# A change to a kernel

A Trainium2 kernel in Tile. Each change is traced through the code before it is run; then its result is given, and at the end why.

## The inputs

From the reference program:

~~~python
D_MODEL = 1024
BATCH = 1
SEQ = 256
DEPTH = 1
D_MIX = D_MODEL
D_CONV = D_MIX // 2
CONV_GROUPS = 8
D_GLA = D_MIX - D_CONV
GLA_HEADS = 4
HEAD_V = D_GLA // GLA_HEADS
HEAD_K = HEAD_V // 2
D_GLA_K = GLA_HEADS * HEAD_K
GATE_RANK = 16
GATE_NORMALIZER = 16.0
CHUNK = 64
D_FF = 2816
CONV_WIDTH = 3
EPS = 1e-6
SPLIT_SIZES = (D_CONV, D_CONV, D_CONV,
               D_GLA_K, D_GLA_K, D_GLA, D_GLA,
               GATE_RANK, GATE_RANK)
D_IN = sum(SPLIT_SIZES)
QBLK = 128
P_DIM = 256
MLA_HEADS = 8
Q_LORA = 256
KV_LORA = 128
NOPE_D = 64
ROPE_D = 32
V_D = 64
ROPE_THETA = 10000.0
ML_HEADS = 4
ML_HD = 128
ML_W = ML_HEADS * ML_HD
CONV_K = 4
MIX_W = MLA_HEADS * V_D + ML_W
IN_W = Q_LORA + KV_LORA + ROPE_D + ML_W + ML_W + ML_HEADS + ML_HEADS
N_GROUPS = 4
EXPERTS_PER_GROUP = 8
N_EXPERTS = N_GROUPS * EXPERTS_PER_GROUP
TOP_K = 2
D_EXPERT = 256
MOE_BLK = 128
_drawn_inputs = setup_inputs
def setup_inputs(seed=0):
    out = dict(first_inputs(seed))
    for name, value in second_inputs(seed + 1).items():
        if name != "x":
            out[name + "_2"] = value
    return out
def setup_inputs(seed=0):
    import zlib
    import numpy as np
    out = dict(_drawn_inputs(seed))
    spreads = {}
    factors = {'gate_bias_fwd': 2.871,
     'gate_bias_bwd': 2.804,
     'q_norm_g_2': 8.0,
     'kv_norm_g_2': 7.984,
     'conv_b_2': 3.882,
     'b_igate_2': 64.0,
     'mh_norm_g_2': 13.791,
     'ml_skip_2': 24.863,
     'b_router_group_2': 64.0,
     'b_router_expert_2': 42.057,
     'norm_ple_g_2': 64.0,
     'norm_ffn_g_2': 6.189}
    for name, (base, spread) in spreads.items():
        noise = np.random.default_rng([zlib.crc32(name.encode()), seed]).standard_normal(out[name].shape)
        drawn = base * np.exp(spread * noise) if base else spread * noise
        out[name] = jnp.asarray(drawn.astype(out[name].dtype))
    for name, factor in factors.items():
        out[name] = (out[name] * factor).astype(out[name].dtype)
    return out
~~~

## The kernel

This version passes the check below. Parts that the changes do not touch are left out, as marked.

~~~python
import itertools
import math
from contextlib import ExitStack
import numpy as np
import concourse.bass as bass
import concourse.tile as tile
from concourse import mybir
FT = mybir.dt.float32
FR = mybir.dt.float32r
BF = mybir.dt.bfloat16
I32 = mybir.dt.int32
U32 = mybir.dt.uint32
AF = mybir.ActivationFunctionType
OP = mybir.AluOpType
AX = mybir.AxisListType
PSUM = bass.MemoryType.PSUM
T = 256
D = 1024
KT = 8
FF = 22
EPS = 1e-6
QUADS = (4, 6, 8, 10, 12, 14)
BLOCKS = [(4, 6), (0, 1), (2, 3), (8, 10), (12, 14)]
UNITS = [g for b in BLOCKS for g in b]
SPARE = 6
AFTER = UNITS[UNITS.index(SPARE) + 1]
COLS = {}
def _col_layout():
    at = 0
# ... lines 30 to 36 stand in the diff
NCOL = _col_layout()
WARM = 10
class Act:
    SETS = {AF.Exp: "natural_log_exp_and_others", AF.Ln: "natural_log_exp_and_others", AF.Silu: "silu_and_others",
            AF.Tanh: "silu_and_others", AF.Sin: "silu_and_others"}
# ... lines 42 to 44 left out
        self.now, self.users, self.load, self.block = None, [], None, None
# ... lines 46 to 48 left out
    def table(self, name):
        b = self.tc.nc.cur_bb
        if b is not self.block:
# ... lines 52 to 57 left out
    def activation(self, out, in_, func, **kw):
        name = self.SETS.get(func)
        if name:
            self.table(name)
        i = self.eng.activation(out, in_, func, **kw)
        if name:
            if self.load is not None:
                self.order(i.ins, self.load)
            self.users.append(i.ins)
        return i
class Kern:
    def __init__(self, ctx, tc, I, out, dump=None):
        self.ctx, self.tc, self.I, self.out, self.dump = ctx, tc, I, out, dump
        self.keep = None
        self.nc = tc.nc
        self.V, self.A, self.PE, self.SP, self.G = self.nc.vector, Act(tc), self.nc.tensor, self.nc.sync, self.nc.gpsimd
    def col(self, name, i=0, rows=slice(None)):
        at, n = COLS[name]
        return self.cols[rows, at + i:at + i + 1]
    def split(self, hl, src, scale=None, eng=None):
        h, l = hl if isinstance(hl, tuple) else (hl[:, 0], hl[:, 1])
        if scale is None:
            a = self.A.activation(h, src, AF.Copy)
            v = (eng or self.V).tensor_tensor(l, src, h.bitcast(FT), op=OP.subtract)
        else:
            a = self.A.activation(h, src, AF.Copy, scale=scale)
            v = self.V.scalar_tensor_tensor(l, src, scale, h.bitcast(FT), op0=OP.mult, op1=OP.subtract)
# ... lines 85 to 87 left out
    def mm3(self, ps, wH, wL, xH, xL, first, last):
        self.mm(ps, wH, xH, first, False)
        self.mm(ps, wH, xL, False, False)
        self.mm(ps, wL, xH, False, last)
    def mm(self, ps, lhsT, rhs, first=True, last=True):
        return self.kept(self.PE.matmul(ps, lhsT, rhs, start=first, stop=last, skip_group_check=True))
    def warm(self, n, ps=None):
        ps = ps or self.bank()
# ... lines 96 to 98 left out
    def kept(self, i):
        if self.keep:
            if self.keep is not True:
                self.A.order(i.ins, self.keep.ins)
            self.keep = i
        return i
    def rsqrt(self, out, src):
        self.A.activation(out, src, AF.Ln, bias=self.epsc[:, 0:1])
        self.A.activation(out, out, AF.Exp, scale=-0.5)
    def acc(self, name="acc"):
        return self.pp.tile([128, 512], FT, name=name, tag="acc", bufs=4)
    def bank(self, name="mm"):
        return self.pp.tile([128, 512], FT, name=name, tag="mm", bufs=4)
# ... lines 112 to 132 left out
    def _prep(self, eng=None):
        u = self.n_prep
        pg, i = self.where[u]
        while pg not in self.raw_t:
# ... lines 137 to 153 left out
    def pump(self, after=(), most=4, eng=None, ahead=3):
# ... lines 155 to 161 left out
        bank = bank or self.bank
        ps = [bank(), bank()]
# ... lines 164 to 179 left out
    def rows_product(self, acc, hls, acts, first, last):
        for b in range(4):
            for i, (hl, a) in enumerate(zip(hls, acts)):
                for s in range(2):
                    ms = slice((2 * b + s) * 128, (2 * b + s + 1) * 128)
                    self.mm3(acc[b][:, s * T:(s + 1) * T], hl[:, 0, ms], hl[:, 1, ms], a[:, 0], a[:, 1],
                             first and i == 0 and s == 0, last and i == len(hls) - 1)
    def run(self):
        tc, ctx = self.tc, self.ctx
        self.const = ctx.enter_context(tc.tile_pool(name="const", bufs=1))
# ... lines 190 to 199 left out
        self.lp = ctx.enter_context(tc.tile_pool(name="long", bufs=1, reuse_waits="tile"))
        with tc.tile_pool(name="b1", bufs=1) as self.b1:
# ... lines 202 to 212 left out
    def consts(self):
        V, G, c = self.V, self.G, self.const
        jp = self.bm.tile([128, 128], I32, name="jp")
        G.iota(jp, pattern=[[1, 128]], base=0, channel_multiplier=-1)
        self.ident = c.tile([128, 128], FT, name="ident")
        V.tensor_scalar(self.ident, jp, 0, None, op0=OP.is_equal)
        self.ident1 = self.bm.tile([128, 128], FT, name="ident1")
        V.tensor_scalar(self.ident1, self.ident, 1.0, None, op0=OP.add)
        self.upper = self.bm.tile([128, 128], I32, name="upper")
# ... lines 222 to 230 stand in the diff
        I, b1, c, bm = self.I, self.b1, self.const, self.bm
        mm, mm3, col = self.mm, self.mm3, self.col
        self.cols = c.tile([128, NCOL], FT, name="cols")
        xT = self.xT = c.tile([128, KT, T], FT, name="xT", tag="c8")
        self.onb = c.tile([128, 128], BF, name="onb")
# ... lines 236 to 242 left out
        A.dma_start(self.cols, I["cols"])
        self._load()
        SP.dma_start(*self.first_page[0])
        SP.dma_start(lr_raw, I["w_lr"])
        SP.dma_start(*self.first_page[1])
        for j in range(1, 4):
            if j == 2:
                SP.dma_start(*self.first_page[2])
# ... lines 251 to 257 stand in the diff
        G.memset(self.epsc[:, 1:2], 1.0)
        xHL = self.two("xHL", [128, KT, T])
        sq = b1.tile([128, KT, T], FT, name="sq", tag="w8", bufs=3)
        lrw = bm.tile([128, 2, KT, 32], FR, name="lrw")
        self.split(lrw, lr_raw)
        for kt in range(KT):
            self.split((xHL[0][:, kt], xHL[1][:, kt]), xT[:, kt], col("g_mix", kt))
# ... lines 265 to 277 left out
        rb_b2 = rb[:, None, :].to_broadcast([128, 2, T])
        rb2_b2 = rb2[:, None, :].to_broadcast([128, 2, T])
# ... lines 280 to 293 left out
        V.scalar_tensor_tensor(q, pq, 0.125, rb_b2, op0=OP.mult, op1=OP.mult)
        V.tensor_tensor(k, pk, rb_b2, op=OP.mult)
        V.tensor_tensor(rb2, rb, rb, op=OP.mult)
# ... lines 297 to 305 left out
        for s in range(4):
            src = ppre[s // 2][:, (s % 2) * T:(s % 2 + 1) * T]
            A.activation(e[:, s], src, AF.Abs, bias=col("gate_bias", s))
            V.tensor_scalar(mn[:, s], src, col("gate_bias", s), 0.0, op0=OP.add, op1=OP.min)
        A.activation(e, e, AF.Exp, scale=-1.0)
        A.activation(e, e, AF.Ln, bias=self.epsc[:, 1:2])
# ... lines 312 to 324 left out
        A.activation(en, cmf, AF.Exp, scale=-1.0 / 16)
        A.activation(ep, cmf, AF.Exp, scale=1.0 / 16)
        A.activation(fac, fac, AF.Exp, scale=1.0 / 16)
# ... lines 328 to 349 left out
        for g, pg in enumerate(self.strips()):
            V.tensor_tensor(sgo[:, 2 * g:2 * g + 2], pg, rb_b2, op=OP.mult)
        ps = [[self.acc() for r in range(2)] for d in range(2)]
        at = bm.tile([128, 2, 2, 2, 128], FT, name="at")
# ... lines 354 to 360 left out
        pt = self.bank()
# ... lines 362 to 403 left out
        V.tensor_tensor(gcr, pc, rb2_b2, op=OP.mult)
        V.tensor_tensor(u0, pv_, gcr, op=OP.mult)
# ... lines 406 to 432 left out
        V.tensor_tensor(gcr, pc, rb2_b2, op=OP.mult)
        pv_, pb = self.strips()
        V.tensor_tensor(u1, pv_, gcr, op=OP.mult)
# ... lines 436 to 438 left out
        acc = [self.acc() for _ in range(4)]
# ... lines 440 to 452 left out
    def boundary(self, acc, xT, g_post, g_next, xHL, fill):
        V, A, b1, mm, col = self.V, self.A, self.b1, self.mm, self.col
        sq = b1.tile([128, KT, T], FT, name="sqy", tag="w8", bufs=3)
        y = b1.tile([128, KT, T], FT, name="yg", tag="w8", bufs=3)
        ps = self.bank()
# ... lines 458 to 472 left out
        before = {}
        def seq(eng, i):
            if eng in before:
                A.order(i.ins, before[eng].ins)
            before[eng] = i
# ... lines 478 to 517 left out
        ps = self.bank()
        before = self.last_mm
        self.A.order(self.mm(ps[:, 0:T], self.onesD, self.sq[:, 0]).ins, before.ins)
        self.rsqrt(out, ps[:, 0:T])
    def feed_forward(self):
        V, A, b1, col, tc = self.V, self.A, self.b1, self.col, self.tc
# ... lines 524 to 528 left out
        acc = [self.acc() for _ in range(4)]
        NG = FF // 2
        aHL = {}
        for n in range(NG + 1):
            for m in {NG - 2: (NG - 2, NG - 1), NG - 1: (), NG: ()}.get(n, (n,)):
                pg = self.strips()
# ... lines 535 to 578 left out
    def consts2(self, ff, done):
        V, A, G, SP, c, b2c, I, col = self.V, self.A, self.G, self.SP, self.const, self.b2c, self.I, self.col
        def memset(out, value):
            A.order(G.memset(out, value).ins, self.folded.ins)
        self.w_m = b2c.tile([128, 3, 4, 128], FT, name="w_m")
        SP.dma_start(self.w_m, I["w_m"])
        self.wr = c.tile([128, KT, 36], FT, name="wr")
# ... lines 586 to 588 left out
        at = COLS["g_moe"][0]
# ... lines 590 to 598 left out
        V.tensor_scalar(ang[r], ang[r], col("rope", 0, r), None, op0=OP.mult)
        V.tensor_scalar(kk[r], ang[r], 1.0 / (2 * math.pi), col("rope", 1, r), op0=OP.mult, op1=OP.add)
        V.tensor_scalar(kk[r], kk[r], 12582912.0, None, op0=OP.add)
# ... lines 602 to 604 left out
        V.tensor_scalar(ang[r], ang[r], col("rope", 2, r), 3.1415925, op0=OP.add, op1=OP.min)
        V.tensor_scalar(ang[r], ang[r], -3.1415925, None, op0=OP.max)
        A.activation(cs[r], ang[r], AF.Sin)
        V.tensor_scalar(cs[r], cs[r], col("rope", 3, r), None, op0=OP.mult)
        tri = self.tri = b2c.tile([128, 384], FT, name="tri")
        memset(tri, 0.0)
        for a0 in (0, 256):
            G.affine_select(out=tri[:, a0:a0 + 128], in_=tri[:, a0:a0 + 128], pattern=[[1, 128]], base=0,
                            channel_multiplier=-1, compare_op=OP.is_ge, fill=1e30)
# ... lines 614 to 631 left out
    def ple(self, n, pHL):
        hl = self.take().rearrange("p a (k n) -> p a k n", k=2)
        ns = slice(n * 512, (n + 1) * 512)
# ... lines 635 to 642 left out
    def block2(self):
        tc = self.tc
        V, A, G, PE, SP = self.V, self.A, self.G, self.PE, self.SP
        mm, mm3, col = self.mm, self.mm3, self.col
        lp = self.lp
        ring = self.ctx.enter_context(tc.tile_pool(name="ring0", bufs=1, reuse_waits="tile"))
        self.first = {j: ring.tile([128, 2048], FT, name="pg", tag=f"pg{j}") for j in (15, 16)}
# ... lines 650 to 662 left out
        first_pt = [b2.tile([128, 384], FT, name="pt", tag="pt", bufs=3)]
# ... lines 664 to 672 left out
        V.tensor_tensor(fz[g], pmi[g, 0], r3[g], op=OP.mult)
# ... lines 674 to 676 left out
        A.activation(fe[g], fz[g], AF.Abs, bias=col("gate_if", 1, g))
        A.activation(fe[g], fe[g], AF.Exp, scale=-1.0)
        A.activation(fe[g], fe[g], AF.Ln, bias=self.epsc[g, 1:2])
# ... lines 680 to 694 left out
            V.tensor_scalar(fz[g], fz[g], col("gate_if", 1, g), 0.0, op0=OP.add, op1=OP.min)
            V.tensor_tensor_scan(out=bb[g], data0=fz[g], data1=fe[g], initial=0.0, op0=OP.add, op1=OP.subtract)
            V.scalar_tensor_tensor(rows[g, 0], iz[g], col("gate_if", 0, g), bb[g], op0=OP.add, op1=OP.subtract)
# ... lines 698 to 709 left out
        for b, ps in enumerate(self.strips(lambda kt: compressed() if kt == 4 else None, bank=self.acc)):
# ... lines 711 to 719 left out
        for b, ps in enumerate(pz):
            V.tensor_tensor(sz[:, 2 * b:2 * b + 2], ps, r3b, op=OP.mult)
        hl = self.take()
        for h in range(4):
            ps = self.bank()
            for s in range(2):
                ws = slice((2 * h + s) * 64, (2 * h + s + 1) * 64)
# ... lines 727 to 770 left out
        def attend(hp, p0, p1):
            po = self.acc()
            for s in range(2):
# ... lines 774 to 778 left out
                pt = first_pt.pop() if first_pt else b2.tile([128, 384], FT, name="pt", tag="pt", bufs=3)
# ... lines 780 to 784 left out
                hs = slice(h * 64, (h + 1) * 64)
# ... lines 786 to 892 left out
        ring = self.ctx.enter_context(tc.tile_pool(name="ring", bufs=1, reuse_waits="tile"))
        self.first.update({j: ring.tile([128, 2048], FT, name="pg", tag=f"pg{j}") for j in range(13)})
        self.rings.update({j: ring for j in range(13)})
        self.load_pages(self.slots.index("raw", 3))
        acc = [[self.acc() for n in range(2)] for t in range(2)]
# ... lines 898 to 902 left out
        def part(t, n, kts, c0=0, c1=512):
            ts, ns = slice(t * 128, (t + 1) * 128), slice(n * 512 + c0, n * 512 + c1)
# ... lines 905 to 934 left out
        seq = self.seq
# ... lines 936 to 957 left out
    def seq(self, e, i, n=None):
        for j in [i] if n is None else itertools.islice(i, n):
            if e in self.seqs:
                self.A.order(j.ins, self.seqs[e].ins)
            self.seqs[e] = j
    def x3_init(self, ps):
        self.x3_ps = ps
        self.x3 = self.const.tile([128, 2, D], FT, name="x3", tag="c8")
        self.x3T = self.lp.tile([128, 2, KT, 128], FT, name="x3T", tag="hlB1")
        self.ss = self.lp.tile([128, 5], FT, name="ss")
        self.r4 = self.lp.tile([128, 2], FT, name="r4")
# ... lines 969 to 975 left out
    def x3_squares(self, t, n, junk):
        return self.A.activation(junk[:, 4 * n:4 * n + 4].rearrange("p k m -> p (k m)"), self.x3_ps[t][n], AF.Square,
                                 accum_out=self.ss[:, 2 * t + n:2 * t + n + 1])
# ... lines 979 to 986 left out
    def x3_columns(self, t, n, k0=0, k1=4, pt=None):
        pt = pt or self.bank()
# ... lines 989 to 998 left out
    slots = ["hlB0", 15, 16, 0, "raw", 3, 1, 2, 4, 5, 6, 12, 11, 9, 7, 8, 10, "raw", "raw", "hlA0", "hlA1", 13, "hlB1"]
    NS = len(slots)
    def page_init(self):
        self.n_page, self.last_page = 0, None
        self.order, self.done, self.tiles = [], set(), {}
# ... lines 1004 to 1006 left out
        for g in UNITS:
            up = [k for j in range(4) for k in self.places(g, j)]
            self.todo += down + up if g == AFTER else up + down
# ... lines 1010 to 1013 left out
    def places(g, j):
        return [(g, j), (g + 1, j)] if g in QUADS else [(g, j)]
    def page(self, src, dt=FT):
        j = self.slots[self.n_page % self.NS]
# ... lines 1018 to 1022 left out
        else:
            t = self.first.pop(j, None) or self.rings[j].tile([128, 2048], dt, name="pg", tag=f"pg{j}")
        if src is not None:
            i = self.SP.dma_start(t if len(src.shape) == 2 else t.rearrange("p (e n) -> p e n", e=2), src)
            if self.last_page is not None:
# ... lines 1028 to 1030 left out
    def load_pages(self, n=None):
        if n is None:
            n = self.NS + next((i for i, k in enumerate(self.order) if k not in self.done), len(self.order))
        while self.todo and self.n_page < n:
            g, j = k = self.todo.pop(0)
# ... lines 1036 to 1042 left out
        V = self.V
        yi = pool.tile([128, n], I32, name="rs_i", tag="rs_i", bufs=2)
        t = pool.tile([128, n], FT, name="rs_t", tag="rs_t", bufs=2)
        V.tensor_scalar(yi, x.bitcast(I32), 1, None, op0=OP.logical_shift_right)
# ... lines 1047 to 1053 left out
    def moe(self):
        tc, lp = self.tc, self.lp
        V, A, G, PE, I = self.V, self.A, self.G, self.PE, self.I
        mm, col, seq = self.mm, self.col, self.seq
        ctx = self.ctx
        self.rings[13] = ctx.enter_context(tc.tile_pool(name="ring2", bufs=1, reuse_waits="tile"))
        self.first[13] = self.rings[13].tile([128, 2048], FT, name="pg", tag="pg13")
        mp = self.mp = ctx.enter_context(tc.tile_pool(name="moe", bufs=1, side="right", reuse_waits="tile"))
        pages, load_pages = self.epages, self.load_pages
# ... lines 1063 to 1069 stand in the diff
        ics = [places(0, 512 * UNITS[0])]
        ie = mp.tile([1, 32], BF, name="ie")
        G.iota(ie, pattern=[[256, 32]], base=0, channel_multiplier=0, allow_small_or_imprecise_dtypes=True)
        ig = mp.tile([128, 8], FT, name="ig")
        G.iota(ig, pattern=[[1024, 8]], base=0, channel_multiplier=0, allow_small_or_imprecise_dtypes=True)
        upb, onb = self.upb, self.onb
        x3, r4 = self.x3, self.r4
# ... lines 1077 to 1083 stand in the diff
            yield V.scalar_tensor_tensor(gh[:, t], ic, c1, gh[:, t], op0=OP.is_equal, op1=OP.add)
        prk = self.logits[1]
        def ranks(t):
            at = prk[:, 64 + 32 * t:96 + 32 * t]
            mm(at, onb[0:1], ie, True, False)
# ... lines 1089 to 1092 left out
        def codes(t):
            for n in range(2):
                yield V.scalar_tensor_tensor(jo[:, t, n], self.routed[t][0][:, n], 1.0, prk[:, 64 + 32 * t:96 + 32 * t],
                                             op0=OP.mult, op1=OP.mult, accum_out=cw[:, n, t:t + 1])
            yield from one_hot(ics[0], gh0, t, cw[:, 0, t:t + 1], cw[:, 1, t:t + 1])
        ghs, xgs = {0: gh0}, {}
        gps = {}
        def gather_mm(b, k2, t):
            gh = ghs[b]
            ps = gps.get((b, k2)) or gps.setdefault((b, k2), self.bank())
            for k in range(2):
                kt = 2 * k2 + k
                mm(ps[:, k * T:(k + 1) * T], x3[:, t, kt * 128:(kt + 1) * 128], gh[:, t], t + k == 0, t == 1)
        def gather(b, k2, pin=lambda e, i: None):
            if b not in xgs:
                xgs[b] = [mp.tile([128, KT, 128], FT, name="xg", tag="xg", bufs=2) for _ in range(2)]
            xg = xgs[b]
# ... lines 1110 to 1112 left out
            ps = gps.pop((b, k2))
            for k in range(2):
                kt = 2 * k2 + k
                pin(A, A.activation(xg[0][:, kt], ps[:, k * T:k * T + 128], AF.Copy, scale=col("g_moe", kt)))
            for k in range(2):
# ... lines 1118 to 1123 stand in the diff
            seq(V, steps, 1)
            seq(V, one, 1)
        gps[0, 0] = self.warm(7)
        for k2 in range(2):
            gather_mm(0, k2, 0)
# ... lines 1129 to 1136 left out
        counts = mp.tile([1, 34], I32, name="counts")
        most = rt[0][:, 0:2]
        seq(V, V.tensor_copy(counts[:, 0:32], pmx[0:1]))
        seq(V, V.tensor_reduce(most[:, 0:1], pmx, axis=AX.X, op=OP.max))
        seq(V, V.tensor_reduce(most[:, 1:2], pmx[:, 2 * QUADS[0]:2 * QUADS[0] + 4 * len(QUADS)], axis=AX.X, op=OP.max))
        pu = self.bank()
        gather(0, 0, seq)
        gather(0, 1, seq)
        gather(0, 2)
        for t in range(2):
            seq(A, A.activation(rt[t][:, 4:8], rt[t][:, 4:8], AF.Exp, accum_out=rt[t][:, 8:9]))
            seq(A, A.activation(rt[t][:, 3:4], rt[t][:, 3:4], AF.Exp))
# ... lines 1149 to 1182 stand in the diff
                return [(slice(32 * i, 32 * i + 32), g + i // 2, i % 2) for i in range(4)]
            return [(slice(64 * e, 64 * e + 64), g, e) for e in range(2)]
        def up(g, ps=None, kts=range(KT)):
            at = UNITS.index(g)
            xg = xgs[at // 2][at % 2]
            ps = ps or self.bank()
            for kt in kts:
                for es, pg, e in experts(g):
                    mm(ps[es], xg[:, kt, es], pages[pg, kt // 2][:, e, kt % 2], kt == 0, kt == KT - 1)
# ... lines 1192 to 1201 stand in the diff
            for f in range(2):
                self.kept(PE.transpose(ps[:, f * 128:(f + 1) * 128], a[:, f * 128:(f + 1) * 128], self.ident))
            at = mp.tile([128, 2, 128], FT, name="eat", tag="eat")
# ... lines 1205 to 1211 stand in the diff
                if g == UNITS[-1]:
                    self.warm(6, ps)
                ns = slice(n * 512, (n + 1) * 512)
                for f in range(2):
# ... lines 1216 to 1230 stand in the diff
        up(UNITS[0], pu, range(4))
        self.keep = None
        gather(0, 3)
# ... lines 1234 to 1275 stand in the diff
            self.keep = None
# ... lines 1277 to 1287 stand in the diff
        scatter(UNITS[-1])
        self.tail(acc, wpg)
    def route(self, t, scr):
        V, pw = self.V, self.pw
        lg, gl, eq, lm, other, rt, s = (scr[:, a:b] for a, b in ((0, 32), (32, 36), (36, 68), (68, 100), (164, 168),
# ... lines 1293 to 1295 left out
        yield V.scalar_tensor_tensor(scr[:, 0:36], self.logits[t][:, 0:36], self.r4[:, t:t + 1], self.br, op0=OP.mult,
                                     op1=OP.add)
        def first(out, x, m, compare):
            n = x.shape[-1]
            yield V.tensor_reduce(m, x, axis=AX.X, op=OP.max)
            yield V.scalar_tensor_tensor(eq[:, 0:n], x, m, pw[:, 0:n], op0=OP.is_equal, op1=OP.mult, accum_out=s)
            yield V.tensor_scalar(out, eq[:, 0:n], 2.0, s, op0=OP.mult, op1=compare)
        yield from first(other, gl, rt[:, 0:1], OP.is_le)
        yield V.scalar_tensor_tensor(lm.rearrange("p (g e) -> p g e", g=4), other[:, :, None].to_broadcast([128, 4, 8]),
                                     -1e30, lg.rearrange("p (g e) -> p g e", g=4), op0=OP.mult, op1=OP.add)
        yield from first(oh[:, 0], lm, rt[:, 1:2], OP.is_gt)
        yield V.scalar_tensor_tensor(lm, oh[:, 0], -3e30, lm, op0=OP.mult, op1=OP.add)
        yield from first(oh[:, 1], lm, rt[:, 2:3], OP.is_gt)
# ... lines 1309 to 1331 stand in the diff
                for j in range(6):
                    G.dma_start(pg[j // 2][:, (j % 2) * 1024:(j % 2 + 1) * 1024],
# ... lines 1334 to 1341 stand in the diff
                    ps = self.bank()
                    ks = slice(kt * 128, (kt + 1) * 128)
                    for t in range(2):
                        mm(ps[:, 0:NS], self.x3[:, t, ks], gh[:, t], t == 0, t == 1)
                    V.tensor_scalar(xg[:, kt], ps[:, 0:NS], col("g_moe", kt), None, op0=OP.mult)
                for q in range(chunks):
                    ps = self.bank()
                    for kt in range(KT):
# ... lines 1350 to 1369 stand in the diff
                    at = mp.tile([128, 2, n], FT, name="eato", tag="eat")
                    V.tensor_copy(at, pt[:, 0:2 * n].rearrange("p (f s) -> p f s", f=2))
                    y = mp.tile([128, D], FT, name="yo", tag="y")
                    w = pg[2].rearrange("p (h f c) -> p h f c", h=2, f=2)
                    for h in range(2):
                        hs = slice(h * 512, (h + 1) * 512)
# ... lines 1376 to 1382 stand in the diff
            V.tensor_scalar(ids, ids, 256.0, None, op0=OP.add)
    def tail(self, acc, wpg):
        lp, mp = self.lp, self.mp
        V, A, PE, SP, I = self.V, self.A, self.PE, self.SP, self.I
        gf = mp.tile([128, D], FT, name="gf", tag="xg", bufs=2)
        SP.dma_start(gf, self.bcast_rows(I["g_final"], D))
        last = dict(zip("AV", self.last))
        def seq(e, i):
            A.order(i.ins, last[e].ins)
            last[e] = i
            return i
        def split(hl, src, scale=None):
            for e, i in zip("AV", self.split(hl, src, scale)):
                seq(e, i)
        hls = [self.page(None, FR).rearrange("p (a n) -> p a n", a=2) for _ in range(KT)]
        def weight(kt):
            split(hls[kt], wpg[kt // 2][:, (kt % 2) * 1024:(kt % 2 + 1) * 1024], self.col("g_ple", kt))
        x4 = self.page(None).rearrange("p (t n) -> p t n", t=2)
        if self.dump == "x4":
            for t in range(2):
                for n in range(2):
                    V.tensor_copy(x4[:, t, n * 512:(n + 1) * 512], acc[t][n])
            SP.dma_start(self.out, x4)
# ... lines 1406 to 1412 stand in the diff
            ps = self.bank()
            for k in range(4):
                kt = 4 * n + k
                PE.transpose(ps[:, k * 128:(k + 1) * 128], x4[:, t, kt * 128:(kt + 1) * 128], self.ident)
            split(xHL[t][:, :, half[n]], ps)
        def product(ps, t, ns, kt):
            ks = slice(kt * 128, (kt + 1) * 128)
            self.mm3(ps, xHL[t][:, 0, ks], xHL[t][:, 1, ks], hls[kt][:, 0, ns], hls[kt][:, 1, ns], kt == 0, kt == KT - 1)
        seq("V", V.tensor_copy(x4[:, 0, half[0]], acc[0][0]))
        weight(0)
        seq("A", A.activation(x4[:, 0, half[1]], acc[0][1], AF.Copy))
# ... lines 1424 to 1426 left out
        def squares(t):
            for n in range(2):
                seq("A", A.activation(tmp[:, n], x4[:, t, half[n]], AF.Square, accum_out=ss[:, 2 * t + n:2 * t + n + 1]))
        for kt in range(KT):
            if kt == 4:
                seq("V", V.tensor_copy(x4[:, 1, half[0]], acc[1][0]))
                seq("A", A.activation(x4[:, 1, half[1]], acc[1][1], AF.Copy))
# ... lines 1434 to 1443 left out
        for t in range(2):
# ... lines 1445 to 1447 left out
            self.rsqrt_col(mp, r5[:, t:t + 1], s1, 1)
        out = self.page(None).rearrange("p (t n) -> p t n", t=2)
        s6 = mp.tile([128, 4], FT, name="s6")
        r6 = mp.tile([128, 2], FT, name="r6")
        turn = iter((0, 1) * 3)
        def piece(ps, t, ns):
            th = tmp[:, next(turn), 0:ns.stop - ns.start]
            seq("A", A.activation(th, ps, AF.Tanh, scale=r5[:, t:t + 1]))
            seq("V", V.scalar_tensor_tensor(th, th, 1.0, self.pl[:, t, ns], op0=OP.add, op1=OP.mult))
            seq("V", V.tensor_tensor(x4[:, t, ns], x4[:, t, ns], th, op=OP.add))
            return th
        def gain(eng, t, ns):
            eng.tensor_tensor(x4[:, t, ns], x4[:, t, ns], gf[:, ns], op=OP.mult)
        for n in range(2):
            th = piece(ps0[n], 0, half[n])
            A.activation(th, x4[:, 0, half[n]], AF.Square, accum_out=s6[:, n:n + 1])
        V.tensor_tensor(s6[:, 0:1], s6[:, 0:1], s6[:, 1:2], op=OP.add)
        V.tensor_scalar(s6[:, 0:1], s6[:, 0:1], 1.0 / D, EPS, op0=OP.mult, op1=OP.add)
        self.rsqrt_col(mp, r6[:, 0:1], s6[:, 0:1], 1)
        for n in range(2):
            gain(self.G, 0, half[n])
        cuts = [slice(0, 512), slice(512, 768), slice(768, 1024)]
        for i, ns in enumerate(cuts):
            ps = self.bank()[:, 0:ns.stop - ns.start]
# ... lines 1472 to 1476 left out
            else:
                seq("V", V.scalar_tensor_tensor(th, x4[:, 1, ns], 1.0, x4[:, 1, ns], op0=OP.mult, op1=OP.mult,
                                                accum_out=s6[:, 1 + i:2 + i]))
            if i < 2:
                gain(self.G, 1, ns)
# ... lines 1482 to 1487 left out
        A.activation(r6[:, 1:2], s6[:, 3:4], AF.Ln, bias=s6[:, 1:2], scale=1.0 / D)
        A.activation(r6[:, 1:2], r6[:, 1:2], AF.Exp, scale=-0.5)
        gain(V, 1, cuts[2])
        A.activation(out[:, 1, half[0]], x4[:, 1, half[0]], AF.Copy, scale=r6[:, 1:2])
# ... lines 1492 to 1494 left out
def _strip(w, cols):
    k = w.shape[0] // 128
    return w[:, cols].reshape(k, 128, -1).transpose(1, 0, 2)
def _unit(a):
    return np.ascontiguousarray(a).reshape(128, 1024)
def _pages(units):
    assert len(units) % 2 == 0
    u = np.stack(units).reshape(len(units) // 2, 2, 128, 1024).transpose(0, 2, 1, 3)
    return np.ascontiguousarray(u).reshape(len(units) // 2, 128, 2048)
def layout(x):
    f = np.float32
    g = {k: np.asarray(v) for k, v in x.items()}
    A = {}
    A["xT"] = np.ascontiguousarray(g["x"][0].T.reshape(8, 128, T).transpose(1, 0, 2))
    cols = np.zeros((128, NCOL), f)
    def put(name, a):
        at, n = COLS[name]
        a = np.asarray(a, f)
        cols[:a.shape[1], at:at + n] = a.reshape(n, -1).T
# ... lines 1514 to 1518 left out
    put("gate_bias", np.concatenate([g["gate_bias_fwd"].reshape(2, 128), g["gate_bias_bwd"].reshape(2, 128)]))
# ... lines 1520 to 1528 left out
    put("g_moe", g["norm_ffn_g_2"].reshape(8, 128))
    put("g_ple", g["norm_ple_g_2"].reshape(8, 128))
    at = COLS["gate_if"][0]
    cols[32:36, at] = g["b_igate_2"][0]
    cols[32:36, at + 1] = g["b_fgate_2"][0]
    at = COLS["rope"][0]
    inv = (f(1) / np.power(f(10000.0), np.arange(0, 32, 2, dtype=f) / f(32))).astype(f)
    cols[64:128, at] = np.tile(inv, 4)
    cols[64:96, at + 1] = 0.25
    cols[64:96, at + 2] = math.pi / 2
# ... lines 1539 to 1550 stand in the diff
    A["w_lr"] = np.ascontiguousarray(_strip(w_in, ar(3072, 3104)))
    up = np.zeros((32, 512), f)
    up[0:16, 0:256] = g["gate_up_fwd"][0]
    up[16:32, 256:512] = g["gate_up_bwd"][0]
    A["gate_up"] = up
    units = []
    def four(w, starts):
        c4 = _strip(w, np.concatenate([ar(at, at + 128) for at in starts]))
# ... lines 1559 to 1580 left out
    A["pos"] = np.ascontiguousarray(g["positions_2"][0])
    w = g["w_in_2"][0]
    sw = np.concatenate([ar(16, 32), ar(0, 16)])
    misc = np.zeros((1024, 128), f)
# ... lines 1585 to 1589 left out
    four(np.concatenate([misc, w[:, 256:384], w[:, 0:256]], 1), (0, 128, 256, 384))
# ... lines 1591 to 1593 left out
    units.append(_unit(np.concatenate([w[:, :, :64].reshape(128, 512), w[:, :, 64:].reshape(128, 512)], 1)))
    w = g["w_uq_2"][0].reshape(2, 128, 8, 96).transpose(1, 2, 0, 3)
    w = np.concatenate([w, w[..., 64 + sw]], -1)
    for h in range(2):
        units.append(_unit(w[:, 4 * h:4 * h + 4]))
    units.append(np.zeros((128, 1024), f))
# ... lines 1600 to 1602 left out
    A["w_m"] = np.ascontiguousarray(np.stack([g["w_mq_2"][0], g["w_mk_2"][0], g["w_mv_2"][0]]).transpose(2, 0, 1, 3))
    A["pT"] = np.ascontiguousarray(g["p_2"][0, 0].T.reshape(2, 128, T).transpose(1, 0, 2))
    wr = np.concatenate([g["w_router_expert_2"][0], g["w_router_group_2"][0]], 1)
    A["w_r"] = np.ascontiguousarray(_strip(wr, ar(36)))
    A["b_r"] = np.concatenate([g["b_router_expert_2"][0], g["b_router_group_2"][0]])
    gu = np.concatenate([g["w_gate_e_2"][0], g["w_up_e_2"][0]], -1).reshape(32, 4, 2, 128, 512).transpose(0, 1, 3, 2, 4)
# ... lines 1609 to 1628 left out
~~~

## The check

Each version is built for the chip and then run in the instruction-level simulator with its race detector on. The run must end, and the outputs must be finite and agree with the reference within bounds. A version can fail by a data race, a semaphore race, a deadlock, NaN or inf, wrong values, a read of memory that it has not written, or a refusal by the build. The simulator fills memory that was never written with NaN and refuses most reads of bytes that still belong to an earlier tile. Tile gives a tile its slot at its first write; tiles of one tag take their slots in the order in which the code first writes them, while other ready work may be reordered; a deadlock over slots is found when the kernel is built. The race detector takes semaphore waits and drains, with what follows from them, as order. Queue order serves between TensorE's matmuls and transposes, except in the row-tile case below; on another engine it does not order a compute instruction's write after an earlier compute instruction's read, whatever the distance. It also counts as data races, when nothing orders them, two engines on one PSUM bank and 32-partition quadrant, reads included; two matmuls from different row tiles of one tiling mode into one bank and quadrant; and two Pool instructions in which different Q7 cores both read or both write the same 16 partitions, the cores being counted from each operand's start partition. A wait on an engine's compute instruction covers its earlier compute instructions. Most reads of SBUF or PSUM bytes last written under another tensor's name are refused, padding included.

## Change 1, to the kernel above

~~~diff
--- before.py
+++ after.py
@@ -30,7 +30,7 @@
     for name, n in (("g_mix", 8), ("g_mix_post", 8), ("g_ffn", 8), ("g_ffn_post", 8), ("conv_a", 12),
                     ("gate_bias", 4), ("head_norm", 1), ("conv_ffn", 132), ("g_mix2", 8), ("g_q", 2),
                     ("g_kv", 1), ("conv_w", 16), ("conv_b", 4), ("mh_norm", 4), ("ml_skip", 4),
-                    ("g_moe", 8), ("g_ple", 8), ("gate_if", 2), ("rope", 4), ("slot", 16)):
+                    ("g_moe", 8), ("g_ple", 8), ("gate_if", 2), ("rope", 4)):
         COLS[name] = (at, n)
         at += n
     return at
@@ -222,9 +222,6 @@
         V.tensor_scalar(self.upper, jp, 0, None, op0=OP.is_gt)
         self.upb = c.tile([128, 128], BF, name="upb")
         V.tensor_scalar(self.upb, jp, 0, None, op0=OP.is_gt)
-        self.ones = c.tile([128, 128], FT, name="ones")
-        G.memset(self.ones, 1.0)
-        self.onesh = c.tile([128, 128], FT, name="onesh")
         G.memset(self.onesh, 1.0 / 128)
     def mixer(self, bm_cm):
         V, A, G, PE, SP = self.V, self.A, self.G, self.PE, self.SP
@@ -251,7 +248,8 @@
             SP.dma_start(xT[:, 2 * j:2 * j + 2], I["xT"][:, 2 * j:2 * j + 2])
         self._load()
         self._load()
-        self.onesD = c.tile([128, 128], FT, name="onesD")
+        ones = c.tile([128, 2, 128], FT, name="ones", tag="ones")
+        self.onesD, self.onesh = ones[:, 0], ones[:, 1]
         G.memset(self.onesD, 1.0 / D)
         self.epsc = c.tile([128, 2], FT, name="epsc")
         G.memset(self.epsc[:, 0:1], EPS)
@@ -1063,7 +1061,7 @@
         load_pages(self.NS - 2)
         def places(b, base=0):
             n = 32 if BLOCKS[b][0] in QUADS else 64
-            ic = mp.tile([128, T], FT, name="ic", tag="ic")
+            ic = self.const.tile([128, T], FT, name="ic", tag="ones")
             G.iota(ic.rearrange("p (e r) -> p e r", r=n), pattern=[[256, T // n], [1, n]], base=base, channel_multiplier=0,
                    allow_small_or_imprecise_dtypes=True)
             return ic
@@ -1077,7 +1075,7 @@
         scr = mp.tile([128, 308], FT, name="scr", tag="y")
         jo = scr[:, 0:128].rearrange("p (t n e) -> p t n e", t=2, n=2)
         pk = self.pk
-        cw = mp.tile([128, 5, 2], FT, name="cw")
+        cw = mp.tile([128, 4, 2], FT, name="cw")
         gh0 = mp.tile([128, 2, T], FT, name="gh", tag="gh")
         def one_hot(ic, gh, t, c0, c1):
             yield V.tensor_scalar(gh[:, t], ic, c0, None, op0=OP.is_equal)
@@ -1118,6 +1116,10 @@
                 kt = 2 * k2 + k
                 pin(V, V.tensor_scalar(xg[1][:, kt], ps[:, k * T + 128:(k + 1) * T], col("g_moe", kt), None, op0=OP.mult))
         self.keep = True
+        for t in range(2):
+            for n in range(2):
+                ns = slice(n * 512, n * 512 + 512)
+                seq(A, A.activation(x3[:, t, ns], x3[:, t, ns], AF.Copy, scale=r4[:, t:t + 1]))
         ranks(0)
         steps, one = self.route(1, scr[:, 128:308]), codes(0)
         for _ in range(4):
@@ -1149,34 +1151,35 @@
             seq(V, V.scalar_tensor_tensor(rt[t][:, 8:9], rt[t][:, 3:4], 1.0, rt[t][:, 8:9], op0=OP.add, op1=OP.mult))
             V.reciprocal(cw[:, 2, t:t + 1], rt[t][:, 8:9])
             V.tensor_tensor(cw[:, 3, t:t + 1], cw[:, 2, t:t + 1], rt[t][:, 3:4], op=OP.mult)
-        V.tensor_copy(cw[:, 4], r4)
         V.scalar_tensor_tensor(most[:, 1:2], most[:, 1:2], 32.0, most[:, 0:1], op0=OP.add, op1=OP.max)
         V.tensor_copy(counts[:, 32:34], most[0:1])
         cg = mp.tile([128, 2, 2, 8], FT, name="cg")
         load_pages(self.NS)
         acc = self.x3_ps
         gts = {}
+        def code(b, n, t):
+            at = BLOCKS[b][0] // 2
+            return cg[:, n, t, at:at + 1] if b else cw[:, n, t:t + 1]
         def gather_prep(b):
-            gh = mp.tile([128, 2, T], FT, name="gh", tag="gh")
+            ghs[b] = mp.tile([128, 2, T], FT, name="gh", tag="gh")
             if b == 1 or (BLOCKS[b][0] in QUADS) != (BLOCKS[b - 1][0] in QUADS):
                 ics.append(places(b))
-            at = BLOCKS[b][0] // 2
             for t in range(2):
-                list(one_hot(ics[-1], gh, t, cg[:, 0, t, at:at + 1], cg[:, 1, t, at:at + 1]))
-            ghs[b] = gh
-        def scatter_prep(g):
-            gt = mp.tile([128, T], FT, name="gt", tag="gt", bufs=2)
-            ws = mp.tile([128, 4], FT, name="wsl", tag="wsl", bufs=3)
-            pid = col("slot", g)
-            V.tensor_scalar(gt, rowb[:, 0], pid, None, op0=OP.is_equal)
-            V.scalar_tensor_tensor(gt, rowb[:, 1], pid, gt, op0=OP.is_equal, op1=OP.add)
-            jk = mp.tile([128, T], FT, name="jk", tag="ea")
-            for n in range(2):
-                V.scalar_tensor_tensor(jk, rowb[:, n], pid, rowb[:, 2 + n], op0=OP.is_equal, op1=OP.mult,
-                                       accum_out=ws[:, n:n + 1])
-            V.tensor_tensor(ws[:, 2:3], ws[:, 0:1], ws[:, 1:2], op=OP.add)
-            V.scalar_tensor_tensor(jk, gt, 1.0, rowb[:, 4], op0=OP.mult, op1=OP.mult, accum_out=ws[:, 3:4])
-            gts[g] = (gt, ws[:, 2:3], ws[:, 3:4])
+                list(one_hot(ics[-1], ghs[b], t, code(b, 0, t), code(b, 1, t)))
+        def weights(i):
+            w = mp.tile([128, 2, 2, 128], FT, name="w", tag="y")
+            ic = ics[-1][:, (i % 2) * 128:(i % 2 + 1) * 128]
+            for t in range(2):
+                for n in range(2):
+                    V.tensor_scalar(w[:, t, n], ic, code(i // 2, n, t), cw[:, 2 + n, t:t + 1], op0=OP.is_equal, op1=OP.mult)
+                V.tensor_tensor(w[:, t, 0], w[:, t, 0], w[:, t, 1], op=OP.add)
+            return w
+        def weights_t(i, w):
+            ps = self.bank()
+            for t in range(2):
+                self.kept(PE.transpose(ps[:, t * 128:(t + 1) * 128], w[:, t, 0], self.ident))
+            gts[UNITS[i]] = mp.tile([128, T], FT, name="gt", tag="gt", bufs=2)
+            A.activation(gts[UNITS[i]], ps[:, 0:T], AF.Copy)
         ys = {}
         def experts(g):
             if g in QUADS:
@@ -1192,10 +1195,10 @@
             if kts[-1] == KT - 1:
                 self.used(g, range(4))
             return ps
-        def glu(g, ps):
-            a = mp.tile([128, T], FT, name="ea", tag="ea")
-            A.activation(a, ps[:, 0:T], AF.Silu, scale=gts[g][2])
-            V.scalar_tensor_tensor(a, ps[:, T:2 * T], gts[g][2], a, op0=OP.mult, op1=OP.mult)
+        def glu(ps):
+            a = self.const.tile([128, T], FT, name="ea", tag="wr")
+            A.activation(a, ps[:, 0:T], AF.Silu)
+            V.tensor_tensor(a, ps[:, T:2 * T], a, op=OP.mult)
             return a
         def act_t(a):
             ps = self.bank()
@@ -1205,7 +1208,6 @@
             V.tensor_copy(at, ps[:, 0:T].rearrange("p (f s) -> p f s", f=2))
             return at
         def down(g, at):
-            ws = gts[g][1]
             y = mp.tile([128, D], FT, name="y", tag="y")
             for n in range(2):
                 ps = self.bank()
@@ -1216,15 +1218,15 @@
                     for es, pg, e in experts(g):
                         mm(ps[es], at[:, f, es], pages[pg, 4 + n][:, e, f], f == 0, f == 1)
                 if n:
-                    v = V.tensor_scalar(y[:, ns], ps, ws, None, op0=OP.mult)
+                    v = V.tensor_copy(y[:, ns], ps)
                 else:
-                    a = A.activation(y[:, ns], ps, AF.Copy, scale=ws)
+                    a = A.activation(y[:, ns], ps, AF.Copy)
             self.last = a, v
             ys[g] = y
             if g != SPARE:
                 self.used(g, (4, 5))
         def scatter(g):
-            gt, y = gts.pop(g)[0], ys.pop(g)
+            gt, y = gts.pop(g), ys.pop(g)
             for n in range(2):
                 for t in range(2):
                     mm(acc[t][n], gt[:, t * 128:(t + 1) * 128], y[:, n * 512:(n + 1) * 512], False, g == UNITS[-1])
@@ -1234,42 +1236,32 @@
         up(UNITS[0], pu, range(4, KT))
         V.tensor_tensor(cg, cw[:, 0:2, :, None].to_broadcast([128, 2, 2, 8]),
                         ig[:, None, None].to_broadcast([128, 2, 2, 8]), op=OP.subtract)
-        rowb = mp.tile([128, 5, T], FT, name="rowb", tag="rowb")
-        pr = [self.bank(), self.bank()]
-        for t in range(2):
-            dg = mp.tile([128, 5, 128], FT, name="dg", tag="y")
-            V.tensor_tensor(dg, self.ident[:, None].to_broadcast([128, 5, 128]),
-                            cw[:, :, t, None].to_broadcast([128, 5, 128]), op=OP.mult)
-            mm(pr[0], self.ones, dg[:, 0:4].rearrange("p n k -> p (n k)"))
-            A.activation(rowb[:, 0:4, t * 128:(t + 1) * 128], pr[0].rearrange("p (n k) -> p n k", n=4), AF.Copy)
-            if t == 0:
-                pr[0] = self.bank()
-            mm(pr[1][:, t * 128:(t + 1) * 128], self.ones, dg[:, 4])
-        A.activation(rowb[:, 4], pr[1][:, 0:T], AF.Copy)
-        scatter_prep(UNITS[0])
+        weights_t(0, weights(0))
         for i, g in enumerate(UNITS):
             prev, after = UNITS[i - 1] if i else None, UNITS[i + 1] if i + 1 < len(UNITS) else None
-            a = glu(g, pu)
+            a = glu(pu)
             b = i // 2 + 1 if i // 2 + 1 < len(BLOCKS) else None
-            if b and i % 2 == 0:
-                gather_prep(b)
             self.keep = True
             if b and i % 2:
                 gather(b, 2)
                 gather(b, 3)
             if after is None:
                 at = act_t(a)
-            if prev is not None and g not in (AFTER, UNITS[-2]):
+            if prev is not None and g != AFTER:
                 scatter(prev)
             if prev is not None and after is not None:
                 at = act_t(a)
+            if after is not None:
+                w = weights(i + 1)
+            if b and i % 2 == 0:
+                gather_prep(b)
             if after is not None and g != SPARE:
                 pu = up(after)
+            if after is not None:
+                weights_t(i + 1, w)
             if b and i % 2 == 0:
                 gather(b, 0)
                 gather(b, 1)
-            if g == UNITS[-2]:
-                scatter(prev)
             if prev is None:
                 at = act_t(a)
             down(g, at)
@@ -1277,11 +1269,9 @@
             if g == SPARE:
                 scatter(g)
                 load_pages()
-                self.overflow(acc, cw, rowb, counts)
+                self.overflow(acc, cw, counts)
                 self.used(g, (4, 5))
                 pu = up(after)
-            if after is not None:
-                scatter_prep(after)
             load_pages()
         wpg = [self.page(I["wpg"][j]) for j in range(4)]
         self.pl = self.page(self.pl_dram).rearrange("p (t n) -> p t n", t=2)
@@ -1309,23 +1299,21 @@
         yield V.tensor_tensor(self.pk[:, t], oh[:, 0], oh[:, 1], op=OP.add)
         yield V.tensor_tensor(rt[:, 3:4], rt[:, 2:3], rt[:, 1:2], op=OP.subtract)
         yield V.tensor_scalar(rt[:, 4:8], gl, rt[:, 0:1], None, op0=OP.subtract)
-    def overflow(self, acc, cw, rowb, counts):
+    def overflow(self, acc, cw, counts):
         tc, nc = self.tc, self.nc
         most = nc.values_load(counts[:, 33:34], min_val=0, max_val=T + 32)
         with tc.If(most > 64):
-            self.more_places(2 * QUADS[0], 4 * len(QUADS), 32, 32, 1, acc, cw, rowb, counts)
+            self.more_places(2 * QUADS[0], 4 * len(QUADS), 32, 32, 1, acc, cw, counts)
             most = nc.values_load(counts[:, 32:33], min_val=0, max_val=T)
             with tc.If(most > 64):
-                self.more_places(0, 32, 64, 96, 2, acc, cw, rowb, counts)
-    def more_places(self, first, n_experts, rank, n, chunks, acc, cw, rowb, counts):
+                self.more_places(0, 32, 64, 96, 2, acc, cw, counts)
+    def more_places(self, first, n_experts, rank, n, chunks, acc, cw, counts):
         V, A, G, PE, SP, I, mp = self.V, self.A, self.G, self.PE, self.SP, self.I, self.mp
         mm, col = self.mm, self.col
         pg = [self.tiles[k] for j in (4, 5) for k in self.places(SPARE, j)]
         NS = n * chunks
-        ids = self.const.tile([128, NS + chunks], FT, name="ids", tag="wr")
-        base = first * 256 + rank
-        G.iota(ids[:, 0:NS], pattern=[[1, NS]], base=base, channel_multiplier=0, allow_small_or_imprecise_dtypes=True)
-        G.iota(ids[:, NS:], pattern=[[n, chunks]], base=base, channel_multiplier=1, allow_small_or_imprecise_dtypes=True)
+        ids = pg[3][:, 1536:1536 + NS]
+        G.iota(ids, pattern=[[1, NS]], base=first * 256 + rank, channel_multiplier=0, allow_small_or_imprecise_dtypes=True)
         with self.tc.For_i(first, first + n_experts, 1) as e:
             count = self.nc.values_load(counts[:, bass.ds(e, 1)], min_val=0, max_val=T)
             with self.tc.If(count > rank):
@@ -1334,8 +1322,8 @@
                                 I["we"][bass.ds(e * 6 + j, 1)].rearrange("o p n -> p (o n)"))
                 gh = mp.tile([128, 2, NS], FT, name="gho", tag="gh")
                 for t in range(2):
-                    V.tensor_scalar(gh[:, t], ids[:, 0:NS], cw[:, 0, t:t + 1], None, op0=OP.is_equal)
-                    V.scalar_tensor_tensor(gh[:, t], ids[:, 0:NS], cw[:, 1, t:t + 1], gh[:, t],
+                    V.tensor_scalar(gh[:, t], ids, cw[:, 0, t:t + 1], None, op0=OP.is_equal)
+                    V.scalar_tensor_tensor(gh[:, t], ids, cw[:, 1, t:t + 1], gh[:, t],
                                            op0=OP.is_equal, op1=OP.add)
                 xg = pg[3][:, 0:KT * NS].rearrange("p (k s) -> p k s", k=KT)
                 for kt in range(KT):
@@ -1350,20 +1338,18 @@
                         w = pg[kt // 4].rearrange("p (k n) -> p k n", k=4)
                         mm(ps[0:n], xg[:, kt, q * n:(q + 1) * n], w[:, kt % 4], kt == 0, kt == KT - 1)
                     gt = mp.tile([128, T], FT, name="gto", tag="gt", bufs=2)
-                    jk = mp.tile([128, T], FT, name="jko", tag="ea")
-                    ws = mp.tile([128, 4], FT, name="wso", tag="wsl", bufs=3)
-                    pid = ids[0:n, NS + q:NS + q + 1]
-                    V.tensor_scalar(gt[0:n], rowb[0:n, 0], pid, None, op0=OP.is_equal)
-                    V.scalar_tensor_tensor(gt[0:n], rowb[0:n, 1], pid, gt[0:n], op0=OP.is_equal, op1=OP.add)
-                    for i in range(2):
-                        V.scalar_tensor_tensor(jk[0:n], rowb[0:n, i], pid, rowb[0:n, 2 + i], op0=OP.is_equal, op1=OP.mult,
-                                               accum_out=ws[0:n, i:i + 1])
-                    V.tensor_tensor(ws[0:n, 2:3], ws[0:n, 0:1], ws[0:n, 1:2], op=OP.add)
-                    V.scalar_tensor_tensor(jk[0:n], gt[0:n], 1.0, rowb[0:n, 4], op0=OP.mult, op1=OP.mult,
-                                           accum_out=ws[0:n, 3:4])
-                    a = mp.tile([128, T], FT, name="eao", tag="ea")
-                    A.activation(a[0:n], ps[0:n, 0:T], AF.Silu, scale=ws[0:n, 3:4])
-                    V.scalar_tensor_tensor(a[0:n], ps[0:n, T:2 * T], ws[0:n, 3:4], a[0:n], op0=OP.mult, op1=OP.mult)
+                    for t in range(2):
+                        w = mp.tile([128, 2, n], FT, name="wo", tag="y")
+                        for i in range(2):
+                            V.tensor_scalar(w[:, i], ids[:, q * n:(q + 1) * n], cw[:, i, t:t + 1], cw[:, 2 + i, t:t + 1],
+                                            op0=OP.is_equal, op1=OP.mult)
+                        V.tensor_tensor(w[:, 0], w[:, 0], w[:, 1], op=OP.add)
+                        pt = self.bank()
+                        PE.transpose(pt[0:n, 0:128], w[:, 0], self.ident)
+                        V.tensor_copy(gt[0:n, t * 128:(t + 1) * 128], pt[0:n, 0:128])
+                    a = mp.tile([128, T], FT, name="eao", tag="gh")
+                    A.activation(a[0:n], ps[0:n, 0:T], AF.Silu)
+                    V.tensor_tensor(a[0:n], ps[0:n, T:2 * T], a[0:n], op=OP.mult)
                     pt = self.bank()
                     for f in range(2):
                         PE.transpose(pt[:, f * n:(f + 1) * n], a[0:n, f * 128:(f + 1) * 128], self.ident[0:n, 0:n])
@@ -1376,7 +1362,7 @@
                         ps = self.bank()
                         for f in range(2):
                             mm(ps[0:n], at[:, f], w[:, h, f], f == 0, f == 1)
-                        V.tensor_scalar(y[0:n, hs], ps[0:n], ws[0:n, 2:3], None, op0=OP.mult)
+                        V.tensor_copy(y[0:n, hs], ps[0:n])
                     for t in range(2):
                         for h in range(2):
                             mm(acc[t][h], gt[0:n, t * 128:(t + 1) * 128], y[0:n, h * 512:(h + 1) * 512], False, False)
@@ -1406,7 +1392,7 @@
             return
         xHL = [self.page(None, FR).rearrange("p (a n) -> p a n", a=2) for _ in range(2)]
         ss = mp.tile([128, 4], FT, name="ss5")
-        tmp = mp.tile([128, 2, 512], FT, name="tmp", tag="rowb")
+        tmp = mp.tile([128, 2, 512], FT, name="tmp", tag="xg", bufs=2)
         r5 = mp.tile([128, 2], FT, name="r5")
         half = [slice(0, 512), slice(512, 1024)]
         def transposed(t, n):
@@ -1539,12 +1525,6 @@
     cols[64:96, at + 3] = 1.0
     cols[96:112, at + 3] = -1.0
     cols[112:128, at + 3] = 1.0
-    at = COLS["slot"][0]
-    p = np.arange(128)
-    for n in range(16):
-        cols[:, at + n] = (2 * n + p // 64) * 256 + p % 64
-    for n in QUADS:
-        cols[:, at + n] = (2 * n + p // 32) * 256 + p % 32
     A["cols"] = cols
     w_in = g["w_in"][0]
     ar = np.arange
~~~

### Trace

1. The hunks, in order.
- `COLS` loses `slot` (16 columns); the last hunk drops its fill in `layout`.
- `consts` loses `self.ones` and the `onesh` tile; `G.memset(self.onesh, ...)` stays.
- `mixer` makes `ones` [128, 2, 128], tag `ones`, halves `onesD` and `onesh`.
- `ic` moves to `const`, tag `ones`; `cw` shrinks to [128, 4, 2].
- Four ScalarE copies scale `x3` in place by `r4`.
- `scatter_prep` gives way to `code`, `weights` (tag `y`) and `weights_t` (an `mm` bank, tag `gt`).
- `glu`: `a` in `const`, tag `wr`, no scale. `down`: plain copies.
- Unit loop reordered; `rowb`, `dg`, `pr` removed.
- `more_places`: `ids` inside `pg[3]`; `wo` tag `y`; `eao` tag `gh`; one `pt` bank per t.
- `tail`: `tmp` moves to tag `xg`, bufs 2.

2. Is `self.onesh` bound when `consts` memsets it? The binding is now in `mixer`. The call of `consts` is in lines left out, so the printed code does not settle the order. The two memsets write separate column halves from partition 0, so each Q7 core keeps its own 16 partitions. `slot` was the last column group, so no other offset moves. No printed line still names `self.ones`.

3. Tag `ones`: `ones` is 1024 bytes per partition and `ic` is 256 × 4 = 1024. The first `ic` needs `ones` released. The printed reader of `onesD` lies before `moe`; the printed `tail` norms use `accum_out`, then `rsqrt_col` or Ln and Exp. The readers of `onesh` are left out.

4. Scaling `x3`. Is `r4` written first? `route` reads `self.r4[:, t:t + 1]` in its first step, and `seq(V, steps, 1)` follows the new copies with only `ranks(0)` between, which writes `prk`. Both columns therefore have their writer earlier in the code. `route(1)` also reads `self.logits[1]`, which no printed line of `moe` before it produces, so the router's product precedes the scaling. The residual is `acc = self.x3_ps`, which the copies leave alone. The printed later readers of `x3` are `gather_mm` and the product in `more_places`. Both fed a `Silu` and an up half scaled by `r4`, and both scales are removed, so `r4` enters once. An fp32 SBUF copy with a [128, 1] scale is legal on ScalarE.

5. Does `weights(i)` meet the right `ic`? UNITS = 4, 6, 0, 1, 2, 3, 8, 10, 12, 14; SPARE is i = 1, AFTER is i = 2.
- `weights(0)` and, at i = 0, `weights(1)` run before `gather_prep(1)`: `ics[-1]` has base 512 × 4 = 2048, expert 8 × 256, and `code(0, ...)` gives the absolute `cw`. Columns 0:128 are experts 8 to 11, columns 128:256 experts 12 to 15.
- i = 1: `weights(2)` takes the 64-wide `ic` of block 1 with `cg[..., 0]`. i = 2: `weights(3)`, then `gather_prep(2)` keeps that `ic`. i = 3: `weights(4)` uses `at` = 1, code minus 1024, experts 4 and 5.
- i = 4: `weights(5)` reads the 64-wide `ic`, and only then `gather_prep(3)` writes the 32-wide one. i = 5 to 8 use it with `at` = 4 and 6: experts 16 on and 24 on.
Every old `ic` has its last read before the next iota in code order. `cg` is written just above `weights_t(0, ...)`.

6. Values. `w[:, t, 0]` is token by place, holding the routing weight where a code matches; the transpose gives `gt[place, t * 128 + token]`, the `lhsT` that `scatter` slices. The weight left `down` and entered `gt`. An empty place gathers zeros and has a zero row. Both pointer scalars are fp32, and both `tensor_tensor` inputs start at partition 0. In `glu` only `ps[:, T:2 * T]` is a PSUM input of VectorE.

7. Tag `y`, one slot. Sequence: `scr`, w0; i = 0: w1, y4; i = 1: `scatter(4)`, w2, y6, `scatter(6)`, overflow; i = 2: no scatter, slot already free, w3, y0; i = 8: `scatter(10)`, w9, y12; i = 9: `scatter(12)`, y14. Could a `w` wait on a matmul pinned behind its own transpose? `scatter(prev)` precedes `weights_t` in the `kept` chain, and `weights_t` precedes `down`. The removal of the late scatter at `UNITS[-2]` is what makes i = 8 fit this.

8. Tag `gt`, two slots. gt4, gt6; at i = 1 `scatter(4)` frees one for gt0; `scatter(6)` frees the other. The overflow now runs with gt0 held and one slot free. With `chunks` = 2 the `gto` of q = 1 waits for the `acc` matmuls of q = 0, which need nothing from q = 1. One slot carries it.

9. Tags `wr`, `gh` and `mm`. `a` takes 1024 of the 1152 bytes of `wr`; each `a` is read by `act_t` in its own trip. `gather_prep(b)` at even i follows `gather(b - 1, 3)`. At i = 0 the long-held bank is the new `pu`; the banks of `weights_t`, `gather`, `act_t` and `down` are each emptied by the next lines, so four slots rotate. The two transposes fill columns 0:256 and ScalarE alone reads `ps[:, 0:T]`, ordered by Tile on that tile.

10. `more_places`. `pg` has four pages, (6, 4), (7, 4), (6, 5), (7, 5); the DMAs with j = 0 to 5 fill `pg[0]` to `pg[2]`. First call: NS = 32, `xg` 0:256, `ids` 1536:1568, ranks 32 to 63. Second call: NS = 192, `xg` ends at 8 × 192 = 1536, `ids` 1536:1728, within 2048 and disjoint. The iota writes under the page's own name, after the reads of `down(6)`, and `used(g, (4, 5))` comes after the overflow. The `+ 256` step still covers all of `ids`.
- `eao` takes `gh` after the eight gather products, the last readers of `gho`, which stand before the q loop.
- `wo` at t = 0, t = 1, then `yo`: each is read out before the next is written.
- `w` is rebound to a page view before each weight use.
- Banks: `ps` plus `pt`, with `pu` not live because `g == SPARE` defers `up(after)`. The transpose of [128, n] gives `pt[0:n, 0:128]` for n = 32 or 96.

11. `tail`: `gf` and `tmp` are 4096 bytes each and take the two `xg` slots, freed by `up(12)` and `up(14)`; no third tile of that tag is printed. Space shrinks: `rowb`, `ea`, `ic`, `wsl` leave `moe`, and `const` drops 512 bytes. The removed `rowb` block takes only waits on its own tiles with it.

12. Weighing. No printed line yields a race, a slot cycle, an unwritten read or a changed value. Two points rest on lines left out: the place where `consts` is called, which would stop the build if it came before `ones` is made, and a late reader of `ones`. The riskiest new access among the printed ones is `ids` sharing `pg[3]` with `xg`, closed by `xg = pg[3][:, 0:KT * NS]` ending exactly at 1536. The forecast is a pass.

Verdict before the run: it passes the check (chance of passing: 66 in 100).

### Result

The version deadlocked.

~~~text
DeadlockException: Deadlock detected!
Tile ic_5654 (needed by I-5655, InstIota from kernel.py::1065) is waiting for a slot of tag 'ones' of pool 'const' (bufs=1); all of that tag's slots are held by ic_4924.
Tile gto_5216 (needed by I-5135, BassTileConditionalBlock from kernel.py::1305) is waiting for a slot of tag 'gt' of pool 'moe' (bufs=2); only 1 of that tag's slots is held (by gt_5094), but this control-flow block can't start until as many are free as its body uses.
Tile pb_5447 (needed by I-5448, InstDMACopy from kernel.py::1024) is waiting for a slot of tag 'hlA1' of pool 'long' (bufs=1); all of that tag's slots are held by pb_4756.
If the tiles on a line above must be live at the same time, raise bufs= for their tag or give some of them another tag.
  line 1603, in kernel: with tile.TileContext(nc) as tc:
~~~

## Trying a fix

The second line names the root: `gto_5216`, tag `gt`, two slots, one held by `gt_5094`; the block starts only with as many free as its body uses. In the `chunks` = 2 call `more_places` makes a `gto` for each q, so both slots are wanted; the sequential reuse counted in step 8 does not help. At i = 1 the added `weights_t(i + 1, w)` makes gt0 before `overflow`, while its reader `scatter(0)` comes at i = 3, behind the block. `ic_4924` is likely block 1's `ic`, read again by `weights(4)` and `gather_prep(2)`; that wait and `pb_5447` likely follow from the stalled block. The repair tried here leaves `gt` empty there. Deferring `weights(2)` with its transpose, as `scatter_prep(after)` stood, adds no buffer and keeps `w` out of the block's `y` slot.

~~~diff
--- before.py
+++ after.py
@@ -1252,5 +1252,5 @@
             if prev is not None and after is not None:
                 at = act_t(a)
-            if after is not None:
+            if after is not None and g != SPARE:
                 w = weights(i + 1)
             if b and i % 2 == 0:
@@ -1258,5 +1258,4 @@
             if after is not None and g != SPARE:
                 pu = up(after)
-            if after is not None:
                 weights_t(i + 1, w)
             if b and i % 2 == 0:
@@ -1273,4 +1272,5 @@
                 self.used(g, (4, 5))
                 pu = up(after)
+                weights_t(i + 1, weights(i + 1))
             load_pages()
         wpg = [self.page(I["wpg"][j]) for j in range(4)]
~~~

Before `overflow`, `scatter(4)` and `scatter(6)` have released both `gt` slots and the `y` slot. Afterwards w2 and gt0 are made while `ics[-1]` is still block 1's, then w3, gt1 and y0 follow in slot order. `pu` and the transpose bank need two of four banks. The deferred transposes stand outside the `kept` chain, which is None there. A fault behind the deadlock, in pages or in left-out readers, remains the main risk; a pass is likelier. Chance of passing: 75 in 100.

The patched version passed the check.

The run confirms that with gt0 made after `overflow` the build completes and the check passes; the patched version was not run on a chip. The patch cures the fault for the check: the wait of the block on a slot freed only behind it is gone. It gives up preparing `weights(2)` and its transpose ahead of the overflow. Giving `gto` a tag of its own, which was not tried, would be another place to mend, at the price of space.

## Why change 1 failed

The deciding rule comes from the message: a control-flow block "can't start until as many are free as its body uses". The block waited for a tile whose release waited for the block. The kernel before the change was protected by calling `scatter_prep(after)` only after the overflow, when both earlier units had been scattered.

On a chip. The build stops while the instructions are being ordered, so no program exists and nothing reaches a chip.

The trace in hindsight. Step 8 reached the place and closed it wrongly. It saw that "The overflow now runs with gt0 held and one slot free", then ruled "One slot carries it." It treated the `gto` tiles as straight-line code rotating through a free slot, and did not ask what a `tc.If` block needs at entry, when everything inside is scheduled as one unit.

The diff showed the shift: the removed `if after is not None: scatter_prep(after)` stood below `self.overflow(...)`, while its replacement `weights_t(i + 1, w)` stands above it without the `g != SPARE` guard that `pu = up(after)` carries.

Step 12's "No printed line yields a race, a slot cycle" falls with step 8. Its two open points were not met: the build got past `consts`, and the `ones` slot is held by an `ic`. Step 11's "`const` drops 512 bytes" leaves out the 16 `slot` columns that `cols`, also in `const`, loses (64 bytes per partition before padding); that slip is harmless.

To carry over. When a change moves a tile's first write from after a control-flow block, such as a `tc.If`, to before it, list every tag the block's body allocates and count the slots held across its entry by tiles whose last use comes after it. As the message puts it, the block can't start until as many of that tag's slots are free as its body uses, so one rotating slot may not be enough.
